# A change to a kernel

A Trainium2 kernel in raw Bass. Each change is traced through the code before it is run; then its result is given, and at the end why.

## The inputs

From the reference program:

~~~python
D_MODEL = 1024
BATCH = 1
SEQ = 512
DEPTH = 2
HEAD_DIM = 64
DIFF_HEADS = 4
DIFF_QK_W = DIFF_HEADS * 2 * HEAD_DIM
DIFF_V_W = DIFF_HEADS * 2 * HEAD_DIM
DIL_HEADS = 8
DIL_W = DIL_HEADS * HEAD_DIM
DIL_PATTERNS = ((128, 1), (512, 4), (2048, 16))
HGRN_HEADS = 4
HGRN_DK = 128
HGRN_DV = 128
HGRN_K_W = HGRN_HEADS * HGRN_DK
HGRN_V_W = HGRN_HEADS * HGRN_DV
HGRN_CHUNK = 64
N_BRANCH = 3
D_FF = 2816
Q_BLOCK = 128
NORM_EPS = 1e-6
N_ALIBI = DIFF_HEADS + DIL_HEADS
ALIBI_A_IDX = (0, 3, 6, 9)
ALIBI_B_IDX = (1, 2, 4, 5, 7, 8, 10, 11)
IN_SIZES = (DIFF_QK_W, DIFF_QK_W, DIFF_V_W, DIL_W, DIL_W, DIL_W,
            HGRN_K_W, HGRN_K_W, HGRN_K_W, HGRN_V_W, HGRN_V_W, N_BRANCH * D_MODEL)
D_IN = sum(IN_SIZES)
kernel_name = "hybrid_diffattn_dilated_hgrn2_gated_encoder"
_drawn_inputs = setup_inputs
def setup_inputs(seed: int = 0) -> dict:
    key = jax.random.key(seed)
    ks = jax.random.split(key, 24)
    f32 = jnp.float32
    dense = lambda k, shape, fan_in: jax.random.normal(k, shape, f32) * fan_in ** -0.5
    gain = lambda k, shape: 1.0 + 0.02 * jax.random.normal(k, shape, f32)
    return {
        "x": jax.random.normal(ks[0], (BATCH, SEQ, D_MODEL), f32),
        "ffn1_norm": gain(ks[1], (DEPTH, D_MODEL)),
        "ffn1_w_gate": dense(ks[2], (DEPTH, D_MODEL, D_FF), D_MODEL),
        "ffn1_w_up": dense(ks[3], (DEPTH, D_MODEL, D_FF), D_MODEL),
        "ffn1_w_down": dense(ks[4], (DEPTH, D_FF, D_MODEL), D_FF),
        "mix_norm": gain(ks[5], (DEPTH, D_MODEL)),
        "w_in": dense(ks[6], (DEPTH, D_MODEL, D_IN), D_MODEL),
        "diff_lambda_q1": 0.1 * jax.random.normal(ks[7], (DEPTH, HEAD_DIM), f32),
        "diff_lambda_k1": 0.1 * jax.random.normal(ks[8], (DEPTH, HEAD_DIM), f32),
        "diff_lambda_q2": 0.1 * jax.random.normal(ks[9], (DEPTH, HEAD_DIM), f32),
        "diff_lambda_k2": 0.1 * jax.random.normal(ks[10], (DEPTH, HEAD_DIM), f32),
        "diff_subln": gain(ks[11], (DEPTH, 2 * HEAD_DIM)),
        "hgrn_lower_bounds": 0.1 * jax.random.normal(ks[12], (DEPTH, HGRN_K_W), f32),
        "hgrn_norm": gain(ks[13], (DEPTH, HGRN_DV)),
        "w_branch_a": dense(ks[14], (DEPTH, DIFF_V_W, D_MODEL), DIFF_V_W),
        "w_branch_b": dense(ks[15], (DEPTH, DIL_W, D_MODEL), DIL_W),
        "w_branch_c": dense(ks[16], (DEPTH, HGRN_V_W, D_MODEL), HGRN_V_W),
        "w_out": dense(ks[17], (DEPTH, D_MODEL, D_MODEL), D_MODEL),
        "ffn2_norm": gain(ks[18], (DEPTH, D_MODEL)),
        "ffn2_w_gate": dense(ks[19], (DEPTH, D_MODEL, D_FF), D_MODEL),
        "ffn2_w_up": dense(ks[20], (DEPTH, D_MODEL, D_FF), D_MODEL),
        "ffn2_w_down": dense(ks[21], (DEPTH, D_FF, D_MODEL), D_FF),
        "final_norm": gain(ks[22], (D_MODEL,)),
    }
def setup_inputs(seed=0):
    import zlib
    import numpy as np
    out = dict(_drawn_inputs(seed))
    spreads = {}
    factors = {'ffn1_norm': 3.486,
     'diff_lambda_q2': 5.358,
     'diff_subln': 17.19,
     'hgrn_norm': 22.664,
     'ffn2_norm': 5.394,
     'final_norm': 7.98,
     'hgrn_lower_bounds': 3.149}
    for name, (base, spread) in spreads.items():
        noise = np.random.default_rng([zlib.crc32(name.encode()), seed]).standard_normal(out[name].shape)
        drawn = base * np.exp(spread * noise) if base else spread * noise
        out[name] = __import__('jax').numpy.asarray(drawn.astype(out[name].dtype))
    for name, factor in factors.items():
        out[name] = (out[name] * factor).astype(out[name].dtype)
    return out
~~~

## The kernel

This version passes the check below. Parts that the changes do not touch are left out, as marked.

~~~python
import concourse.bass as bass
from concourse import mybir
import numpy as np
F32 = mybir.dt.float32
F32R = mybir.dt.float32r
U8 = mybir.dt.uint8
BF16 = mybir.dt.bfloat16
ALU = mybir.AluOpType
ACT = mybir.ActivationFunctionType
AX = mybir.AxisListType
DEPTH, D, SEQ, DFF = 2, 1024, 512, 2816
P = 128
KD = D // P
KF = DFF // P
TT_ = SEQ // P
HALF = KF // 2
BRK = 512 // P
MB = KD + BRK
# ... lines 19 to 22 left out
LEVELS = (32, 16, 8, 4, 2, 1)
# ... lines 24 to 27 left out
GU = (0, 136)
DN = (44, 180)
C_P1 = 60
C_P2 = 68
C_P3 = 96
C_P4 = 112
C_P5 = 120
C_P6 = 128
CH = 196
G_FFN1, G_MIX, G_FFN2, G_SUB, G_HG, LB, OMLB, NLAM, NPAR = 0, 8, 16, 24, 25, 26, 30, 34, 36
def build(nc, xT, wgu, wdn, wproj, wmerge, wout, gains, final_g, lb_raw, lam_in, ident_c, masks_c,
# ... lines 39 to 41 left out
    with ctx:
        def at(name, words, offset, dt=F32):
            return nc.alloc_sbuf_tensor_at(name, [P, words], dt, offset=BASE + offset)
        def tiles(t, n=SEQ):
            return t[:, :].rearrange("p (a n) -> p a n", n=n)
        KB = 1024
        raw = tiles(at("raw", 4 * SLOT, 0), SLOT)
        w_hi = tiles(at("w_hi", 2 * SLOT, 24 * KB, F32R), SLOT)
        w_lo = tiles(at("w_lo", 2 * SLOT, 36 * KB, F32R), SLOT)
        x_hi = tiles(at("x_hi", KD * SEQ, 48 * KB, F32R))
        x_lo = tiles(at("x_lo", KD * SEQ, 64 * KB, F32R))
        HB = 80 * KB
        h = tiles(at("h", KD * SEQ, HB))
        ZB = 96 * KB
        zs = lambda s: ZB + 2 * KB * s
        z = tiles(at("z", 52 * SEQ, ZB))
        CB = zs(52)
        SB = CB + 6 * KB
        mask_f = tiles(at("mask_f", len(LEVELS) * P, zs(40)), P)
        act_hi = tiles(at("act_hi", KF * SEQ, zs(0), F32R))
# ... lines 62 to 68 stand in the diff
        ya_hi = tiles(at("ya_hi", 4 * SEQ, zs(0), F32R))
        ya_lo = tiles(at("ya_lo", 4 * SEQ, zs(5), F32R))
        yc_hi = tiles(at("yc_hi", 4 * SEQ, zs(10), F32R))
        yc_lo = tiles(at("yc_lo", 4 * SEQ, zs(15), F32R))
        yb_hi = tiles(at("yb_hi", 4 * SEQ, zs(24), F32R))
        yb_lo = tiles(at("yb_lo", 4 * SEQ, zs(28), F32R))
        merged = tiles(at("merged", KD * SEQ, zs(44)))
        m_hi = tiles(at("m_hi", KD * SEQ, zs(32), F32R))
        m_lo = tiles(at("m_lo", KD * SEQ, zs(0), F32R))
        o_f = at("o_f", SEQ, zs(20))
        o_sq = at("o_sq", SEQ, zs(21))
        gate_t = at("gate_t", SEQ, zs(22))
        gated = at("gated", SEQ, zs(23))
        S = at("S", 8 * SEQ, HB)[:, :].rearrange("p (m t n) -> p m t n", m=2, n=SEQ)
        pT_a = tiles(at("pT_a", 4 * SEQ, HB + 8 * KB))
        pT_b = [tiles(at(f"pT_b{m}", 4 * SEQ, zs(10 + 5 * m))) for m in range(2)]
        bias = tiles(at("bias", 2 * UW, SB), UW)
        q_hi = at("q_hi", SEQ, SB + 7 * KB, F32R)
        k_hi = at("k_hi", SEQ, SB + 9 * KB, F32R)
        q_lo = {"a": at("q_lo_a", SEQ, SB + 4 * UW, F32R), "b": at("q_lo_b", SEQ, zs(20), F32R)}
        k_lo = {"a": at("k_lo_a", SEQ, zs(23), F32R), "b": at("k_lo_b", SEQ, zs(21), F32R)}
        v_st = at("v_st", SEQ, SB + 11 * KB)
        v_tok = at("v_tok", SEQ, SB + 13 * KB)
        nf = tiles(at("nf", 2 * SEQ, HB))
        kk = tiles(at("kk", 2 * SEQ, HB + 4 * KB))
        ln1 = tiles(at("ln1", 2 * SEQ, HB + 8 * KB))
        gg = tiles(at("gg", 2 * SEQ, HB + 12 * KB))
        xy = [nf, ln1]
        run = tiles(at("run", 2 * SEQ, zs(36)))
        qk64 = tiles(at("qk64", 4 * SEQ, zs(38)))
        k_sum = at("k_sum", SEQ, zs(42))
        og_t = at("og_t", SEQ, zs(43))
        qkl = [tiles(at(f"qkl{b}", 2 * SEQ, zs(44 + 2 * b))) for b in range(2)]
        q_far = tiles(at("q_far", 6 * P, zs(48)), P)
        hq = at("hq", SEQ, zs(50))
        hi_st = at("hi_st", SEQ, zs(51))
        AT_ = at("AT", 5 * SEQ, SB)
        AT = tiles(AT_)
        ATd = tiles(AT_, SEQ + P)[:, :, 0:P]
# ... lines 108 to 111 left out
        ones = at("ones", P, CB + 512)
        masks = tiles(at("masks", len(LEVELS) * SEQ, CB + 1 * KB, U8))
        run_mask = at("run_mask", SEQ, CB + 4 * KB, BF16)
        par2 = at("par2", DEPTH * NPAR, CB + 5 * KB)
        small = at("small", 160, CB + 5 * KB + 320)
        par = small[:, 0:36]
        ms, rt, rs = small[:, 36:40], small[:, 40:44], small[:, 44:48]
        neg_max, p_sum, p_rs, p_c2 = small[:, 48:56], small[:, 56:64], small[:, 64:72], small[:, 72:76]
        lb_h = small[:, 76:78]
        warm = small[:, 78:79]
        tot, ttot = small[:, 80:96], small[:, 96:104]
        fin_g = small[:, 104:112]
# ... lines 124 to 130 stand in the diff
            hg_rt hg_rc hg_bc hg_out out_ready gate_ready m_ready""".split()
        sem = {n: ctx.enter_context(nc.semaphore(n)) for n in names}
        x_in = [ctx.enter_context(nc.semaphore(f"x_in{q}")) for q in range(4)]
        raw_in = [ctx.enter_context(nc.semaphore(f"raw_in{s}")) for s in range(4)]
        att = {b: {n: ctx.enter_context(nc.semaphore(f"{n}_{b}")) for n in
                   "tbl stage qk_split vt vtok sc ttr exp pd tr pt pv osq st ms rt rc bc out".split()} for b in "ab"}
        X = type("Sems", (), sem)
        def loaded(l, base, i, c):
            return ((l * (CH // 4) + i) + ((base + c) // 4 + 1)) * 16
        block = ctx.enter_context(nc.Block())
        @block.sync
        def _(sp):
            for q in range(4):
                sp.dma_start(h[:, 2 * q:2 * q + 2, :], xT.rearrange("(k p) n -> p k n", p=P)[:, 2 * q:2 * q + 2, :])\
                    .then_inc(x_in[q], 16)
            def chunk(l, base, i, c, src, row, words):
                n = l * CH + (base + c) + i * 4
# ... lines 148 to 150 left out
            def ffn(l, s):
                with sp.Fori(0, KF // 2) as i:
                    for c in range(4):
                        chunk(l, GU[s], i, c, wgu, l * 88 + i * 4 + (44 * s + c), D)
                with sp.Fori(0, KD // 2) as i:
                    for c in range(4):
                        chunk(l, DN[s], i, c, wdn, l * 32 + i * 4 + (16 * s + c), HALF * P)
            with sp.Fori(0, DEPTH) as l:
                ffn(l, 0)
                with sp.Fori(0, 9) as i:
                    for c in range(4):
                        chunk(l, C_P1, i, c, wproj, l * 44 + i * 4 + c, D)
                with sp.Fori(0, 4) as i:
                    chunk(l, C_P3, i, 0, wproj, l * 44 + i * 2 + 36, D)
                    chunk(l, C_P3, i, 1, wmerge, l * 24 + i * 2, SLOT)
                    chunk(l, C_P3, i, 2, wproj, l * 44 + i * 2 + 37, D)
                    chunk(l, C_P3, i, 3, wmerge, l * 24 + i * 2 + 1, SLOT)
                with sp.Fori(0, 4) as i:
                    for c in range(4):
                        chunk(l, C_P4, i, c, wmerge, l * 24 + i * 4 + (8 + c), SLOT)
                with sp.Fori(0, 2) as i:
                    for c in range(4):
                        chunk(l, C_P6, i, c, wout, l * 8 + i * 4 + c, D)
                ffn(l, 1)
            for k in range(KD):
                sp.wait_ge(X.out_ready, k + 1)
                sp.dma_start(out[k * P:(k + 1) * P, :], h_out[:, k, :]).then_inc(X.out_done, 16)
            sp.wait_ge(X.out_done, 16 * KD)
        @block.gpsimd
        def _(pool):
            pool.sem_inc(X.lo_done, 4)
            def split(l, base, i, c, words):
                n = l * CH + (base + c) + i * 4
                pool.wait_ge(raw_in[c], loaded(l, base, i, c))
                pool.wait_ge(X.chunk_done, n + 1)
                pool.nop(nofuse=True)
                w, hi, lo = raw[:, c, 0:words], w_hi[:, c % 2, 0:words], w_lo[:, c % 2, 0:words]
# ... lines 188 to 205 stand in the diff
                with pool.Fori(0, 4) as i:
                    for c in range(4):
                        split(l, C_P4, i, c, SLOT)
                with pool.Fori(0, 2) as i:
                    for c in range(4):
                        split(l, C_P6, i, c, D)
                ffn(l, 1)
        @block.tensor
        def _(pe):
            pe.sem_inc(X.chunk_done, 2)
            for b in "ab":
                pe.sem_inc(att[b]["sc"], 1)
            mm = nc.tensor.matmul
            def block_products(dst, c, blocks, xh, xl, start, stop):
                for b, k in blocks:
                    w1, w2 = w_hi[:, c % 2, b * P:(b + 1) * P], w_lo[:, c % 2, b * P:(b + 1) * P]
                    first, last = start and b == blocks[0][0], stop and b == blocks[-1][0]
                    mm(dst[:, :], w1, xh(k), start=first, stop=False)
                    mm(dst[:, :], w1, xl(k), start=False, stop=False)
                    m = mm(dst[:, :], w2, xh(k), start=False, stop=last)
                return m
            def weights(l, base, i, c, lag):
                n = l * CH + (base + c) + i * 4
                pe.wait_ge(X.lo_done, n + 5)
                if lag:
                    pe.wait_ge(X.prod_taken, n + 5 - lag)
            def phase_start(l, base):
                pe.wait_ge(X.prod_taken, l * CH + base + 4)
                pe.nop(nofuse=True)
            xh, xl = (lambda k: x_hi[:, k, :]), (lambda k: x_lo[:, k, :])
            def product(l, base, i, c, dst, lag=4):
                weights(l, base, i, c, lag)
                block_products(dst, c, [(k, k) for k in range(KD)], xh, xl, True, True)\
                    .then_inc(X.chunk_done, 1)
# ... lines 240 to 246 stand in the diff
                weights(l, base, i, c, 2)
                block_products(dst, c, [(k, k) for k in range(KD)], xh, xl, True, True)
            def branch_product(c, dst, yh, yl):
                block_products(dst, c, [(KD + k, k) for k in range(BRK)],
                               lambda k: yh[:, k, :], lambda k: yl[:, k, :], True, True)\
                    .then_inc(X.chunk_done, 1)
            def token_sums(sq, dst):
                for t in range(TT_):
                    m = mm(dst[:, t:t + 1], sq[:, t * P:(t + 1) * P], ones[:, 0:1], start=True, stop=True)
                return m
            def spread(dst):
                for t in range(TT_):
                    m = mm(dst[:, t * P:(t + 1) * P], rs[:, t:t + 1].broadcast_to([P, P]), ident[:, :],
                           start=True, stop=True)
                return m
            def norm(nu):
                pe.wait_ge(X.sq_added, nu * KD + KD)
                token_sums(sq_sum, bank[7]).then_inc(X.n_stat, 1)
                pe.wait_ge(X.n_rc, nu + 1)
                spread(bank[6]).then_inc(X.n_bc, 1)
            def ffn(l, s):
                phase_start(l, GU[s])
# ... lines 269 to 275 stand in the diff
                    for c in range(4):
                        weights(l, DN[s], i, c, 0 if c % 2 else 4)
                        pe.wait_ge(X.act_ready, l * 44 + (22 * s + (HALF, KF)[c % 2]))
                        block_products(bank[c - c % 2], c, [(k, (c % 2) * HALF + k) for k in range(HALF)],
# ... lines 280 to 285 left out
            def scores(b, u):
# ... lines 287 to 291 left out
                for g in range(8):
# ... lines 293 to 296 left out
                    q = slice(t * P, (t + 1) * P)
                    dst = bank[4 + g % 2][:, :]
                    mm(dst, q_hi[r, q], k_hi[r, :], start=True, stop=False)
                    mm(dst, q_hi[r, q], k_lo[b][r, :], start=False, stop=False)
                    mm(dst, q_lo[b][r, q], k_hi[r, :], start=False, stop=True).then_inc(a["sc"], 1)
            pe.wait_ge(X.const_in, 32)
            pe.wait_ge(X.pre_lam, 1)
            mm(bank[7][:, 0:4], ones[0:64, :], lamp[0:64, 8:12], start=True, stop=True).then_inc(X.pre_exp, 1)
            with pe.Fori(0, DEPTH) as l:
                norm(l * 3)
# ... lines 307 to 313 stand in the diff
                def level(u, n, lhs, rhs):
                    pe.wait_ge(X.lev_taken, u * 8 + (n + 1))
                    b = bank[4 + n % 2]
                    for t in range(TT_):
                        m = mm(b[:, sl(t)], lhs[:, sl(t)], rhs[:, sl(t)], start=True, stop=True)
                    m.then_inc(X.lev_mm, 1)
                def head(i, last):
# ... lines 321 to 326 left out
                    for t in range(TT_):
                        a, b = slice(t * P, t * P + CS), slice(t * P + CS, (t + 1) * P)
                        mm(bank[5][0:CS, b], qk64[:, 2, a], qk64[:, 0, b], start=True, stop=True)
                        m = mm(bank[5][CS:P, a], qk64[:, 3, b], qk64[:, 1, a], start=True, stop=True)
# ... lines 331 to 336 left out
                    for a in range(4):
                        if a >= 2:
                            pe.wait_ge(X.od_taken, u * 4 + (a - 1))
                        for b in range(4):
                            if a != b:
                                rhs = q_far[:, far[a, b], :] if (a, b) in far else qk64[:, int(a > b), sl(b)]
                                m = mm(bank[6 + a % 2][:, sl(b)], qk64[:, 2 + int(a > b), sl(a)], rhs,
# ... lines 344 to 347 left out
                    for j in range(len(LEVELS)):
# ... lines 349 to 354 left out
                    for a in range(4):
                        m = mm(bank[6][:, :], i_tok[:, sl(a)], AT[:, a, :], start=(a == 0), stop=(a == 3))
# ... lines 357 to 362 left out
                        product(l, C_P2, i * 2, c, bank[c % 4])
                    pe.wait_ge(X.hg_rc, u + 1)
                    spread(bank[7]).then_inc(X.hg_bc, 1)
                with pe.Fori(0, 3) as i:
# ... lines 367 to 373 stand in the diff
                    scores("a", u)
                    gate_product(l, C_P3, i, 1, bank[2])
                    pe.wait_ge(X.hg_out, l * 4 + 4 + 1)
                    branch_product(1, bank[3], yc_hi, yc_lo)
                    pe.wait_ge(A["vtok"], u + 1)
                    for t in range(TT_):
# ... lines 380 to 383 left out
                    product(l, C_P3, i, 2, bank[1], lag=2)
                    pe.wait_ge(A["pt"], u * 4 + 4)
                    for k in range(TT_):
                        m = mm(bank[4][:, :], v_tok[:, k * P:(k + 1) * P], pT_a[:, k, :],
                               start=(k == 0), stop=(k == TT_ - 1))
                    m.then_inc(A["pv"], 1)
                    gate_product(l, C_P3, i, 3, bank[2])
                    pe.wait_ge(A["osq"], u + 1)
                    token_sums(o_sq, bank[5]).then_inc(A["st"], 1)
                    branch_product(3, bank[3], yc_hi, yc_lo)
# ... lines 394 to 400 stand in the diff
                        gate_product(l, C_P4, i, 2 * r, bank[0])
                        scores("b", u)
                        pe.wait_ge(A["out"], l * 4 + 4 + 1)
                        branch_product(2 * r, bank[1], ya_hi, ya_lo)
                        gate_product(l, C_P4, i, 2 * r + 1, bank[2])
# ... lines 406 to 413 left out
                        for m_ in range(2):
                            pe.wait_ge(B["pt"], u * 8 + 4 * (m_ + 1))
                            for k in range(TT_):
                                m = mm(bank[4][64 * m_:64 * m_ + 64, :],
# ... lines 418 to 433 stand in the diff
                                               lambda k: m_lo[:, k, :], k == 0, k == KD - 1)
                        m.then_inc(X.chunk_done, 1)
                norm(l * 3 + 2)
                ffn(l, 1)
            norm(DEPTH * 3)
        @block.scalar
        def _(act):
            A_ = nc.scalar.activation
            act.dma_start(par2[:, :].rearrange("p (l c) -> p l c", l=DEPTH)[:, :, 0:26], gains[:, :, :])\
                .then_inc(X.par_in, 16)
            act.dma_start(lbr, lb_raw[:, :]).then_inc(X.par_in, 16)
            act.dma_start(lamp[0:64, 0:8], lam_in[:, :]).then_inc(X.par_in, 16)
# ... lines 446 to 469 stand in the diff
                        n = l * CH + (GU[s] + 2 * v) + i * 4
                        act.wait_ge(X.chunk_done, n + 3)
                        act.wait_ge(X.prod_taken, n + 2)
                        A_(silu_g[:, v, :], bank[2 * v][:, :], ACT.Silu).then_inc(X.silu_done, 1)
            def take(l, base, i, c, slot):
                n = l * CH + (base + c) + i * 4
                act.wait_ge(X.chunk_done, n + 3)
                act.nop(nofuse=True)
                A_(z[:, bass.ds(slot, 1), :].rearrange("p a n -> p (a n)"), bank[c % 4][:, :], ACT.Copy)\
                    .then_inc(X.prod_taken, 1)
            def gate(l, base, i, c, b, count):
                n = l * CH + (base + c) + i * 4
                act.wait_ge(X.chunk_done, n + 3)
                act.wait_ge(X.gate_done, count + 1)
                A_(gate_t[:, :], bank[b][:, :], ACT.Tanh, scale=0.5).then_inc(X.gate_ready, 1)
            def stage(dst, slot):
                return A_(dst[:, :], z[:, bass.ds(slot, 1), :].rearrange("p a n -> p (a n)"), ACT.Copy)
            def attention_in(a, u, tables, qkv):
# ... lines 488 to 492 left out
                act.nop(nofuse=True)
# ... lines 494 to 497 left out
                A_(v_tok[:, :], bank[6][:, :], ACT.Copy).then_inc(a["vtok"], 1)
                for g in range(8):
                    act.wait_ge(a["ttr"], u * 8 + (g + 1) + 1)
                    A_(S[:, g // 4, g % 4, :], S[:, g // 4, g % 4, :], ACT.Exp, bias=neg_max[:, g:g + 1],
                       scale=-1.0, accum_out=p_sum[:, g:g + 1]).then_inc(a["exp"], 1)
            def p_columns(a, u, n, g, dst):
                t = g % 4
# ... lines 505 to 517 stand in the diff
                    A_(xy[j % 2][:, :, :], xy[j % 2][:, :, :], ACT.Exp).then_inc(X.lv_exp, 1)
                def head_start(i, u, taken):
                    act.wait_ge(X.prod_taken, taken)
                    act.wait_ge(X.lv_mul, u * 6 + 1)
                    act.nop(nofuse=True)
                    stage(hq, i + 10)
                    stage(hi_st, i + 15)
                    act.drain().then_inc(X.hg_stage, 1)
                    act.wait_ge(X.hg_nf, u + 1)
                    A_(kk[:, :, :], nf[:, :, :], ACT.Exp)
                    act.drain()
# ... lines 529 to 537 stand in the diff
                    act.drain().then_inc(X.hg_e, 1)
                    lv(u, 0)
                    lv(u, 1)
                def head(i, last):
                    u = l * 4 + i
                    act.wait_ge(X.hg_it, u + 1)
                    A_(i_tok[:, :], bank[6][:, :], ACT.Copy).then_inc(X.hg_itok, 1)
                    take(l, C_P2, i * 2, 0, i + 1)
                    for a in range(4):
# ... lines 547 to 549 left out
                        for lo_, hi_ in ((0, a), (a + 1, 4)):
                            if hi_ > lo_:
                                A_(AT[:, a, lo_ * P:hi_ * P], bank[6 + a % 2][:, lo_ * P:hi_ * P], ACT.Copy)
# ... lines 553 to 561 left out
                    act.nop(nofuse=True)
                    A_(og_t[:, :], z[:, bass.ds(i + 20, 1), :].rearrange("p a n -> p (a n)"), ACT.Tanh, scale=0.5)\
# ... lines 564 to 568 left out
                    A_(ho_sq[:, :], bank[6][:, :], ACT.Square)
                    A_(ho_f[:, :], bank[6][:, :], ACT.Copy)
                    act.drain().then_inc(X.hg_sq, 1)
                    if not last:
                        head_exps(u + 1)
                        take(l, C_P2, i * 2, 5, i + 25)
                    act.wait_ge(X.hg_ms, u + 1)
                    A_(rt, ms, ACT.Sqrt).then_inc(X.hg_rt, 1)
# ... lines 577 to 581 left out
                for c in range(4):
                    take(l, C_P1, 0, c, 5 * c)
                head_start(0, l * 4, l * CH + (C_P1 + 4 + 4))
                for c in range(4, 6):
                    take(l, C_P1, 0, c, 20 + 4 * (c - 4))
                head_exps(l * 4)
                for c in range(6, 8):
                    take(l, C_P1, 0, c, 20 + 4 * (c - 4))
                with act.Fori(0, 3) as i:
# ... lines 591 to 594 left out
                act.wait_ge(X.prod_taken, l * CH + (C_P3 + 4))
                act.nop(nofuse=True)
                with act.Fori(0, 4) as i:
                    u = l * 4 + i
                    attention_in(A, u, [i], (i + 24, i + 28, i + 32))
                    gate(l, C_P3, i, 1, 2, l * 24 + i * 2)
                    act.wait_ge(A["pd"], u * 4 + 4)
                    for t in range(TT_):
                        p_columns(A, u, 4, t, pT_a)
                    act.wait_ge(A["pv"], u + 1)
                    A_(o_sq[:, :], bank[4][:, :], ACT.Square)
                    A_(o_f[:, :], bank[4][:, :], ACT.Copy)
                    act.drain().then_inc(A["osq"], 1)
                    act.wait_ge(A["ms"], u + 1)
                    A_(rt, ms, ACT.Sqrt).then_inc(A["rt"], 1)
                    gate(l, C_P3, i, 3, 2, l * 24 + i * 2 + 1)
                B = att["b"]
                act.wait_ge(A["out"], l * 4 + 4 + 1)
                act.wait_ge(X.prod_taken, l * CH + (C_P4 + 4))
                act.nop(nofuse=True)
                with act.Fori(0, 2) as i:
                    for r in range(2):
# ... lines 617 to 620 left out
                        gate(l, C_P4, i, 2 * r, 0, l * 24 + i * 4 + (8 + 2 * r))
                        for g in range(8):
                            p_columns(B, u, 8, g, pT_b[g // 4])
                        gate(l, C_P4, i, 2 * r + 1, 2, l * 24 + i * 4 + (9 + 2 * r))
                act.wait_ge(B["out"], l * 4 + 4 + 1)
                act.wait_ge(X.h_saved, l * 16 + 16)
                act.dma_start(h[:, :, :], h_save.rearrange("(k p) n -> p k n", p=P)).then_inc(X.h_back, 16)
# ... lines 628 to 637 stand in the diff
            dve.sem_inc(X.prod_taken, 4)
            dve.sem_inc(X.lev_taken, 2)
            for s in (X.hg_out, X.lv_mul, X.gate_done, att["a"]["ttr"], att["a"]["out"], att["b"]["ttr"], att["b"]["out"]):
# ... lines 641 to 646 stand in the diff
            dve.drain().then_inc(X.pre_lam, 1)
            V.memset(run_mask[:, :].rearrange("p (c t) -> p c t", t=CS)[:, :, 0:1], 0.0)
            V.tensor_tensor(lbt[:, 8:12], lbr[:, 0:4], lbr[:, 4:8], ALU.max)
            dve.drain()
# ... lines 651 to 656 stand in the diff
            dve.drain()
            V.reciprocal(lbt[:, 8:12], lbt[:, 8:12])
            dve.drain()
            for l in range(DEPTH):
# ... lines 661 to 664 left out
                else:
                    V.tensor_tensor(par2[:, p0 + LB:p0 + LB + 4], lbt[:, 4:8], lbt[:, 8:12], ALU.mult)
                V.tensor_scalar(par2[:, p0 + NLAM:p0 + NLAM + 1], lamp[:, 16 + l:17 + l], -lam_init, None, ALU.add)
# ... lines 668 to 672 left out
            for l in range(DEPTH):
                p0 = l * NPAR
                V.tensor_scalar(par2[:, p0 + OMLB:p0 + OMLB + 4], par2[:, p0 + LB:p0 + LB + 4],
                                -1.0, 1.0, ALU.mult, ALU.add)
# ... lines 677 to 698 stand in the diff
                dve.wait_ge(rt_in, nu + 1)
                V.reciprocal(rs, rt).then_inc(done_rc, 1)
            def norm(nu, g0):
                inverse_rms(D, bank[7], X.n_ms, X.n_rt, X.n_rc, nu, X.n_stat)
# ... lines 703 to 713 stand in the diff
                with dve.Fori(0, KF // 2) as i:
                    for v in range(2):
                        n = l * CH + (GU[s] + 2 * v + 1) + i * 4
                        f = i * 2 + v
# ... lines 718 to 725 left out
                        V.tensor_tensor(lo, act_f[:, v, :], hi.bitcast(F32), ALU.subtract)
                        dve.drain().then_inc(X.act_ready, 1)
                V.memset(sq_sum[:, :], 0.0)
                dve.drain()
                with dve.Fori(0, KD // 2) as i:
                    for v in range(2):
# ... lines 732 to 734 left out
                        V.scalar_tensor_tensor(hj, bank[2 * v][:, :], 0.5, hj, ALU.mult, ALU.add)\
                            .then_inc(X.h_upd, 1)
                        dve.drain().then_inc(X.prod_taken, 2)
                        add_square(v, l * 24 + i * 2 + (8 + 16 * s + v))
            def take(l, base, i, c, b, slot):
                n = l * CH + (base + c) + i * 4
                dve.wait_ge(X.chunk_done, n + 3)
                dve.nop(nofuse=True)
                V.tensor_copy(z[:, bass.ds(slot, 1), :].rearrange("p a n -> p (a n)"), bank[b][:, :])\
                    .then_inc(X.prod_taken, 1)
            def gated_sum(l, base, i, c, b, count, j, how):
                dve.wait_ge(X.gate_ready, count + 1)
                dve.wait_ge(X.chunk_done, l * CH + (base + c + 3) + i * 4)
                mj = merged[:, bass.ds(j, 1), :].rearrange("p a n -> p (a n)")
                dst = mj if how == "first" else gated[:, :]
                V.scalar_tensor_tensor(dst, gate_t[:, :], 1.0, bank[b][:, :], ALU.add, ALU.mult)
                dve.drain().then_inc(X.prod_taken, 1)
                if how == "first":
                    dve.sem_inc(X.gate_done, 1)
                    return
                V.tensor_tensor(mj if how == "more" else gated[:, :], gated[:, :], mj, ALU.add)
                dve.drain().then_inc(X.gate_done, 1)
                if how == "last":
                    mh = m_hi[:, bass.ds(j, 1), :].rearrange("p a n -> p (a n)")
                    ml = m_lo[:, bass.ds(j, 1), :].rearrange("p a n -> p (a n)")
                    V.tensor_scalar(mh, gated[:, :], 0.5, None, ALU.mult)
                    dve.drain()
                    V.scalar_tensor_tensor(ml, gated[:, :], 0.5, mh.bitcast(F32), ALU.mult, ALU.subtract)
                    dve.drain().then_inc(X.m_ready, 1)
            def row_max(b, u, tables, slots):
                a = att[b]
                dve.wait_ge(a["stage"], u + 1)
                dve.nop(nofuse=True)
                V.tensor_tensor(q_lo[b][:, :], tile_of(z, slots[0]), q_hi[:, :].bitcast(F32), ALU.subtract)
                V.tensor_tensor(k_lo[b][:, :], tile_of(z, slots[1]), k_hi[:, :].bitcast(F32), ALU.subtract)
                dve.drain().then_inc(a["qk_split"], 1)
                dve.wait_ge(a["tbl"], (u + 1) * (16 * tables))
                for g in range(8):
                    m, t = divmod(g, 4)
                    dve.wait_ge(a["sc"], u * 8 + (g + 1) + 1)
                    dve.nop(nofuse=True)
                    V.tensor_tensor_reduce(out=S[:, m, t, :], in0=bank[4 + g % 2][:, :],
                                           in1=bias[:, m if tables == 2 else 0, 384 - t * P:384 - t * P + SEQ],
                                           scale=-SCALE, scalar=3.0e38, op0=ALU.add, op1=ALU.min,
# ... lines 779 to 783 left out
            def split(hi, lo, src):
                V.tensor_copy(hi, src)
                dve.drain()
                V.tensor_tensor(lo, src, hi.bitcast(F32), ALU.subtract)
            tile_of = lambda t, j: t[:, bass.ds(j, 1), :].rearrange("p a n -> p (a n)")
            with dve.Fori(0, DEPTH) as l:
                V.tensor_copy(par, par2[:, bass.ds(l * NPAR, NPAR)])
                dve.drain()
                norm(l * 3, G_FFN1)
                ffn(l, 0)
                norm(l * 3 + 1, G_MIX)
                dve.wait_ge(X.h_saved, l * 16 + 16)
                dve.nop(nofuse=True)
# ... lines 797 to 867 left out
                def head(i, last):
# ... lines 869 to 878 left out
                    for row, outer, d in ((0, 1, 0), (2, 0, 0), (1, 0, 1), (3, 1, 1)):
                        t_in = tot[:, 8 * d:8 * d + 8].rearrange("p (a s) -> p a s", s=2)[:, :, 1 - outer:2 - outer]
                        v = r4(qk64[:, row, :])[:, :, outer, :]
                        V.tensor_tensor(v, v, t_in.broadcast_to([P, TT_, CS]), ALU.mult)
# ... lines 883 to 892 left out
                    for j in range(len(LEVELS)):
                        level_mul(u, j)
                        if j + 2 < len(LEVELS):
# ... lines 896 to 898 left out
                    level_take(u, len(LEVELS) - 1)
# ... lines 900 to 902 left out
                    V.scalar_tensor_tensor(og_t[:, :], og_t[:, :], 1.0, tile_of(z, i + 20), ALU.add, ALU.mult)
# ... lines 904 to 907 left out
                    V.scalar_tensor_tensor(ho_f[:, :], ho_f[:, :], par[:, G_HG:G_HG + 1], bank[7][:, :],
# ... lines 909 to 912 left out
                    split(tile_of(yc_hi, i), tile_of(yc_lo, i), ho_f[:, :])
                    dve.drain().then_inc(X.hg_out, 1)
                head_gates(0, l * 4, l * CH + (C_P1 + 2 + 4))
                head_decays(l * 4)
                with dve.Fori(0, 3) as i:
# ... lines 918 to 920 left out
                with dve.Fori(0, 4) as i:
                    u = l * 4 + i
                    row_max("a", u, 1, (i + 24, i + 28))
                    V.tensor_scalar(p_c2, p_rs[:, 4:8], par[:, NLAM:NLAM + 1], None, ALU.mult)
                    for t in range(TT_):
                        V.tensor_scalar(S[:, 0, t, :], S[:, 0, t, :], p_rs[:, t:t + 1], None, ALU.mult)
                    dve.drain()
                    for t in range(TT_):
                        V.scalar_tensor_tensor(S[:, 0, t, :], S[:, 1, t, :], p_c2[:, t:t + 1], S[:, 0, t, :],
                                               ALU.mult, ALU.add).then_inc(A["pd"], 1)
                    take(l, C_P3, i, 0, 0, i + 36)
                    gated_sum(l, C_P3, i, 1, 3, l * 24 + i * 2, i * 2, "first")
                    take(l, C_P3, i, 2, 1, i + 40)
                    inverse_rms(P, bank[5], A["ms"], A["rt"], A["rc"], u, A["st"])
                    gated_sum(l, C_P3, i, 3, 3, l * 24 + i * 2 + 1, i * 2 + 1, "first")
                    dve.wait_ge(A["bc"], u + 1)
                    V.scalar_tensor_tensor(o_f[:, :], o_f[:, :], par[:, G_SUB:G_SUB + 1], bank[7][:, :],
                                           ALU.mult, ALU.mult)
                    dve.drain()
                    split(tile_of(ya_hi, i), tile_of(ya_lo, i), o_f[:, :])
                    dve.drain().then_inc(A["out"], 1)
                B = att["b"]
                with dve.Fori(0, 2) as i:
                    for r in range(2):
                        u = l * 4 + i * 2 + r
                        p = i * 2 + r
                        row_max("b", u, 2, (p * 5 + 4, p + 36))
                        for g in range(8):
# ... lines 949 to 958 stand in the diff
                V.memset(sq_sum[:, :], 0.0)
                dve.drain()
                dve.wait_ge(X.h_back, l * 16 + 16)
                dve.nop(nofuse=True)
                with dve.Fori(0, 2) as i:
                    for c in range(4):
                        dve.wait_ge(X.chunk_done, l * CH + (C_P6 + c + 3) + i * 4)
                        hj = tile_of(h, i * 4 + c)
                        V.tensor_tensor(hj, bank[c][:, :], hj, ALU.add).then_inc(X.h_upd, 1)
                        dve.drain().then_inc(X.prod_taken, 1)
                        add_square(c % 2, l * 24 + i * 4 + (16 + c))
                norm(l * 3 + 2, G_FFN2)
                ffn(l, 1)
            nu = DEPTH * 3
            inverse_rms(D, bank[7], X.n_ms, X.n_rt, X.n_rc, nu, X.n_stat)
            dve.wait_ge(X.n_bc, nu + 1)
            for k in range(KD):
# ... lines 976 to 991 left out
def level_masks():
    s, t = np.arange(P)[:, None], np.arange(P)[None, :]
    rows = [((s // (2 * m) == t // (2 * m)) & (s // m != t // m)) for m in LEVELS]
    return np.concatenate(rows, axis=1).astype(np.float32)
def kernel(**inputs):
# ... lines 997 to 1013 left out
    for l in range(DEPTH):
        for f in ("ffn1", "ffn2"):
            g = chunks(a[f + "_w_gate"][l], slice(None))
            u = chunks(a[f + "_w_up"][l], slice(None))
            gu.append(np.stack([g, u], axis=1).reshape(-1, P, D))
            d = blocks(a[f + "_w_down"][l], slice(None)).reshape(KD, P, 2, HALF * P).transpose(0, 2, 1, 3)
            dn.append(d.reshape(-1, P, HALF * P))
        proj.append(chunks(a["w_in"][l], order))
        gates = chunks(a["w_in"][l], slice(44, 68)).reshape(3, KD, P, D)
# ... lines 1023 to 1025 left out
    per_p = lambda v: v.reshape(DEPTH, -1, P).transpose(2, 0, 1)
# ... lines 1027 to 1029 left out
    arrays = {
        "xT": a["x"][0].T, "wgu": np.concatenate(gu), "wdn": np.concatenate(dn),
        "wproj": np.concatenate(proj), "wmerge": np.concatenate(mrg), "wout": np.concatenate(wo),
        "gains": gains, "final_g": a["final_norm"].reshape(KD, P).T,
        "lb_raw": per_p(a["hgrn_lower_bounds"]).reshape(P, -1), "lam_in": lam_in,
        "ident": np.eye(P, dtype=np.float32), "masks": level_masks(), "bias": alibi_tables(),
# ... lines 1036 to 1040 left out
    h_save = nc.dram_tensor("h_save", (D, SEQ), F32, kind="Internal").ap()
    out = nc.dram_tensor("out_T", (D, SEQ), F32, kind="ExternalOutput").ap()
# ... lines 1043 to 1045 left out
~~~

## The check

Each version is built for the chip and then run in the instruction-level simulator with its race detector on. The run must end, and the outputs must be finite and agree with the reference within bounds. A version can fail by a data race, a semaphore race, a deadlock, NaN or inf, wrong values, a read of memory that it has not written, or a refusal by the build. The simulator fills memory that was never written with NaN and refuses most reads of bytes that still belong to an earlier tile. The race detector takes semaphore waits and drains, with what follows from them, as order. Queue order serves between TensorE's matmuls and transposes, except in the row-tile case below; on another engine it does not order a compute instruction's write after an earlier compute instruction's read, whatever the distance. It also counts as data races, when nothing orders them, two engines on one PSUM bank and 32-partition quadrant, reads included; two matmuls from different row tiles of one tiling mode into one bank and quadrant; and two Pool instructions in which different Q7 cores both read or both write the same 16 partitions, the cores being counted from each operand's start partition. A wait on an engine's compute instruction covers its earlier compute instructions. Most reads of SBUF or PSUM bytes last written under another tensor's name are refused, padding included.

## Change 1, to the kernel above

~~~diff
--- before.py
+++ after.py
@@ -62,7 +62,7 @@
         act_lo = tiles(at("act_lo", KF * SEQ, zs(22), F32R))
         silu_g = tiles(at("silu_g", 2 * SEQ, zs(44)))
         act_f = tiles(at("act_f", 2 * SEQ, zs(46)))
-        x_f = tiles(at("x_f", 2 * SEQ, zs(48)))
+        x_f = tiles(at("x_f", 4 * SEQ, zs(48)))
         h_out = tiles(at("h_out", KD * SEQ, SB))
         h_sq = tiles(at("h_sq", 2 * SEQ, SB + 10 * KB))
         sq_sum = at("sq_sum", SEQ, SB + 14 * KB)
@@ -124,7 +124,7 @@
         lbr, lbt, lamp = small[:, 112:120], small[:, 120:132], small[:, 132:152]
         bank = [ctx.enter_context(nc.psum_tensor(f"bank{b}", [P, SEQ], F32)) for b in range(8)]
         names = """par_in sq_added const_in lo_done chunk_done prod_taken silu_done act_ready h_upd
-            sq_ready n_stat n_ms n_rt n_rc n_bc xf_ready xhi_ready xn_ready h_saved h_back out_done
+            sq_ready xn_odd n_stat n_ms n_rt n_rc n_bc xf_ready xhi_ready xn_ready h_saved h_back out_done
             pre_lam pre_exp par_ready gate_done
             hg_stage hg_it hg_itok hg_nf hg_ln hg_ar hg_kexp hg_rem hg_e hg_q64 hg_q128
             hg_og lv_sub lv_exp lv_mul lev_mm lev_taken od_mm od_taken hg_pv hg_sq hg_st hg_ms
@@ -188,18 +188,31 @@
                 nc.gpsimd.tensor_scalar(hi, w, 1.0, 0.0, ALU.mult, ALU.add)
                 pool.drain()
                 nc.gpsimd.tensor_tensor(lo, w, hi.bitcast(F32), ALU.subtract).then_inc(X.lo_done, 1)
+            def low_halves(nx):
+                for k in range(1, KD, 2):
+                    pool.wait_ge(X.xhi_ready, nx * KD + (k + 1))
+                    pool.nop(nofuse=True)
+                    nc.gpsimd.tensor_tensor(x_lo[:, k, :], x_f[:, k % 4, :], x_hi[:, k, :].bitcast(F32), ALU.subtract)\
+                        .then_inc(X.xn_odd, 1)
+            def first_splits(l, base, nx):
+                for c in range(4):
+                    if c == 2:
+                        low_halves(nx)
+                    split(l, base, 0, c, D)
             def ffn(l, s):
-                with pool.Fori(0, KF // 2) as i:
-                    for c in range(4):
-                        split(l, GU[s], i, c, D)
+                first_splits(l, GU[s], l * 3 + 2 * s)
+                with pool.Fori(0, KF // 2 - 1) as i:
+                    for c in range(4):
+                        split(l, GU[s] + 4, i, c, D)
                 with pool.Fori(0, KD // 2) as i:
                     for c in range(4):
                         split(l, DN[s], i, c, HALF * P)
             with pool.Fori(0, DEPTH) as l:
                 ffn(l, 0)
-                with pool.Fori(0, 9) as i:
-                    for c in range(4):
-                        split(l, C_P1, i, c, D)
+                first_splits(l, C_P1, l * 3 + 1)
+                with pool.Fori(0, 8) as i:
+                    for c in range(4):
+                        split(l, C_P1 + 4, i, c, D)
                 with pool.Fori(0, 4) as i:
                     for c in range(4):
                         split(l, C_P3, i, c, SLOT if c % 2 else D)
@@ -240,7 +253,10 @@
             def first_product(l, base, i, normed):
                 weights(l, base, i, 0, 4)
                 for k in range(KD):
-                    pe.wait_ge(X.xn_ready, normed + (k + 1))
+                    if k % 2:
+                        pe.wait_ge(X.xn_odd, normed + (k + 1) // 2)
+                    else:
+                        pe.wait_ge(X.xn_ready, normed + (k // 2 + 1))
                     m = block_products(bank[0], 0, [(k, k)], xh, xl, k == 0, k == KD - 1)
                 m.then_inc(X.chunk_done, 1)
             def gate_product(l, base, i, c, dst):
@@ -269,7 +285,7 @@
                 with pe.Fori(0, KF // 2) as i:
                     for c in range(4):
                         if c == 0:
-                            first_product(l, GU[s], i, l * 24 + 16 * s)
+                            first_product(l, GU[s], i, l * 12 + 8 * s)
                         else:
                             product(l, GU[s], i, c, bank[c])
                 with pe.Fori(0, KD // 2) as i:
@@ -307,7 +323,7 @@
                 ffn(l, 0)
                 norm(l * 3 + 1)
                 phase_start(l, C_P1)
-                first_product(l, C_P1, 0, l * 24 + 8)
+                first_product(l, C_P1, 0, l * 12 + 4)
                 for c in range(1, 8):
                     product(l, C_P1, 0, c, bank[c % 4])
                 sl = lambda t: slice(t * P, (t + 1) * P)
@@ -367,7 +383,6 @@
                     head(i, False)
                 head(3, True)
                 A = att["a"]
-                phase_start(l, C_P3)
                 with pe.Fori(0, 4) as i:
                     u = l * 4 + i
                     product(l, C_P3, i, 0, bank[0], lag=2)
@@ -394,7 +409,6 @@
                     pe.wait_ge(A["rc"], u + 1)
                     spread(bank[7]).then_inc(A["bc"], 1)
                 B = att["b"]
-                phase_start(l, C_P4)
                 with pe.Fori(0, 2) as i:
                     for r in range(2):
                         u = l * 4 + i * 2 + r
@@ -418,16 +432,14 @@
                                        v_tok[:, k * P + 64 * m_:k * P + 64 * m_ + 64], pT_b[m_][:, k, :],
                                        start=(k == 0), stop=(k == TT_ - 1))
                         m.then_inc(B["pv"], 1)
-                phase_start(l, C_P5)
                 with pe.Fori(0, 2) as i:
                     for c in range(4):
                         gate_product(l, C_P5, i, c, bank[2 * (c % 2)])
                         pe.wait_ge(B["out"], l * 4 + 4 + 1)
                         branch_product(c, bank[2 * (c % 2) + 1], yb_hi, yb_lo)
-                phase_start(l, C_P6)
                 with pe.Fori(0, 2) as i:
                     for c in range(4):
-                        weights(l, C_P6, i, c, 4)
+                        weights(l, C_P6, i, c, (2, 4, 3, 4)[c])
                         for k in range(KD):
                             pe.wait_ge(X.m_ready, l * KD + (k + 1))
                             m = block_products(bank[c], c, [(k, k)], lambda k: m_hi[:, k, :],
@@ -446,24 +458,20 @@
             act.dma_start(small[:, 104:112], final_g[:, :]).then_inc(X.par_in, 16)
             act.dma_start(ident[:, :], ident_c[:, :]).then_inc(X.const_in, 16)
             act.dma_start(mask_f[:, :, :], masks_c.rearrange("p (j n) -> p j n", n=P)).then_inc(X.const_in, 16)
-            act.wait_ge(X.pre_exp, 1)
-            act.wait_ge(X.pre_lam, 2)
-            A_(lamp[:, 12:16], bank[7][:, 0:4], ACT.Exp)
-            A_(lbt[:, 0:8], lbr, ACT.Exp)
-            act.drain().then_inc(X.pre_exp, 1)
-            def norm(nu):
+            def squares(nu):
                 for k in range(KD):
                     act.wait_ge(X.h_upd, nu * KD + (k + 1))
                     if k >= 2:
                         act.wait_ge(X.sq_added, nu * KD + (k - 1))
                     A_(h_sq[:, k % 2, :], h[:, k, :], ACT.Square).then_inc(X.sq_ready, 1)
+            def root(nu):
                 A_(warm, ones[:, 0:1], ACT.Sqrt)
                 act.wait_ge(X.n_ms, nu + 1)
                 A_(rt, ms, ACT.Sqrt).then_inc(X.n_rt, 1)
             def halves(nx):
                 for k in range(KD):
                     act.wait_ge(X.xf_ready, nx * KD + (k + 1))
-                    A_(x_hi[:, k, :], x_f[:, k % 2, :], ACT.Copy).then_inc(X.xhi_ready, 1)
+                    A_(x_hi[:, k, :], x_f[:, k % 4, :], ACT.Copy).then_inc(X.xhi_ready, 1)
             def ffn(l, s):
                 with act.Fori(0, KF // 2) as i:
                     for v in range(2):
@@ -505,13 +513,21 @@
                 act.wait_ge(a["tr"], u * n + (g + 1))
                 A_(dst[:, :, t * P:(t + 1) * P], bank[6 + g % 2][:, :].rearrange("p (k n) -> p k n", n=P),
                    ACT.Copy).then_inc(a["pt"], 1)
+            squares(0)
+            act.wait_ge(X.pre_exp, 1)
+            act.wait_ge(X.pre_lam, 2)
+            A_(lamp[:, 12:16], bank[7][:, 0:4], ACT.Exp)
+            A_(lbt[:, 0:8], lbr, ACT.Exp)
+            act.drain().then_inc(X.pre_exp, 1)
             with act.Fori(0, DEPTH) as l:
-                norm(l * 3)
+                root(l * 3)
                 halves(l * 3)
                 ffn(l, 0)
-                norm(l * 3 + 1)
+                squares(l * 3 + 1)
+                root(l * 3 + 1)
                 halves(l * 3 + 1)
-                act.wait_ge(X.xn_ready, l * 24 + 16)
+                act.wait_ge(X.xn_ready, l * 12 + 8)
+                act.wait_ge(X.xf_ready, l * 24 + 16)
                 act.dma_start(h_save.rearrange("(k p) n -> p k n", p=P), h[:, :, :]).then_inc(X.h_saved, 16)
                 def lv(u, j):
                     act.wait_ge(X.lv_sub, u * 6 + (j + 1))
@@ -529,9 +545,9 @@
                     A_(ln1[:, :, :], kk[:, :, :], ACT.Ln, bias=1.0)
                     A_(gg[:, :, :], kk[:, :, :], ACT.Ln, bias=1.0, scale=lb_h[:, 0:1])
                     act.drain().then_inc(X.hg_ln, 1)
+                def head_exps(u):
                     act.wait_ge(X.hg_ar, u + 1)
                     A_(kk[:, :, :], nf[:, :, :], ACT.Exp).then_inc(X.hg_kexp, 1)
-                def head_exps(u):
                     act.wait_ge(X.hg_rem, u + 1)
                     A_(qk64[:, 0:2, :], run[:, :, :], ACT.Exp)
                     A_(qk64[:, 2:4, :], qk64[:, 2:4, :], ACT.Exp)
@@ -628,10 +644,12 @@
                 with act.Fori(0, 2) as i:
                     for c in range(4):
                         gate(l, C_P5, i, c, 2 * (c % 2), l * 24 + i * 4 + (16 + c))
-                norm(l * 3 + 2)
+                squares(l * 3 + 2)
+                root(l * 3 + 2)
                 halves(l * 3 + 2)
                 ffn(l, 1)
-            norm(DEPTH * 3)
+                squares(l * 3 + 3)
+            root(DEPTH * 3)
         @block.vector
         def _(dve):
             V = nc.vector
@@ -641,6 +659,17 @@
                 dve.sem_inc(s, 1)
             V.memset(ones[:, :], 1.0)
             V.memset(run_mask[:, :], 1.0)
+            V.memset(sq_sum[:, :], 0.0)
+            dve.drain()
+            def add_square(v, tile):
+                dve.wait_ge(X.sq_ready, tile + 1)
+                V.tensor_tensor(sq_sum[:, :], h_sq[:, v, :], sq_sum[:, :], ALU.add)
+                dve.drain().then_inc(X.sq_added, 1)
+            for k in range(KD):
+                if k % 2 == 0:
+                    dve.wait_ge(x_in[k // 2], 16)
+                    dve.sem_inc(X.h_upd, 2)
+                add_square(k % 2, k)
             dve.wait_ge(X.par_in, 64)
             V.tensor_tensor(lamp[0:64, 8:10], lamp[0:64, 0:2], lamp[0:64, 2:4], ALU.mult)
             V.tensor_tensor(lamp[0:64, 10:12], lamp[0:64, 4:6], lamp[0:64, 6:8], ALU.mult)
@@ -651,6 +680,10 @@
             V.tensor_tensor(lbr[:, 0:4], lbr[:, 0:4], lbt[:, 8:12], ALU.subtract)
             V.tensor_tensor(lbr[:, 4:8], lbr[:, 4:8], lbt[:, 8:12], ALU.subtract)
             dve.drain().then_inc(X.pre_lam, 1)
+            dve.wait_ge(X.const_in, 32)
+            V.tensor_copy(masks[:, :, :].rearrange("p j (a n) -> p j a n", n=P),
+                          mask_f[:, :, :].rearrange("p j (a n) -> p j a n", a=1)
+                          .broadcast_to([P, len(LEVELS), TT_, P]))
             dve.wait_ge(X.pre_exp, 2)
             V.tensor_tensor(lbt[:, 8:12], lbt[:, 0:4], lbt[:, 4:8], ALU.add)
             V.tensor_tensor(lamp[:, 16:18], lamp[:, 14:16], lamp[:, 12:14], ALU.subtract)
@@ -677,22 +710,6 @@
             V.memset(par2[:, NLAM + 1:NLAM + 2], 0.0)
             V.memset(par2[:, NPAR + NLAM + 1:NPAR + NLAM + 2], 0.0)
             dve.drain()
-            V.memset(sq_sum[:, :], 0.0)
-            dve.drain()
-            def add_square(v, tile):
-                dve.wait_ge(X.sq_ready, tile + 1)
-                V.tensor_tensor(sq_sum[:, :], h_sq[:, v, :], sq_sum[:, :], ALU.add)
-                dve.drain().then_inc(X.sq_added, 1)
-            for k in range(KD):
-                if k % 2 == 0:
-                    dve.wait_ge(x_in[k // 2], 16)
-                    dve.sem_inc(X.h_upd, 2)
-                add_square(k % 2, k)
-                if k % 2 == 1 and k < KD - 1:
-                    dve.wait_ge(X.const_in, 32)
-                    V.tensor_copy(masks[:, k - 1:k + 1, :].rearrange("p j (a n) -> p j a n", n=P),
-                                  mask_f[:, k - 1:k + 1, :].rearrange("p j (a n) -> p j a n", a=1)
-                                  .broadcast_to([P, 2, TT_, P]))
             def inverse_rms(width, stat, done_ms, rt_in, done_rc, nu, ready):
                 dve.wait_ge(ready, nu + 1)
                 V.tensor_scalar(ms, stat[:, 0:4], 1.0 / width, EPS, ALU.mult, ALU.add).then_inc(done_ms, 1)
@@ -703,11 +720,13 @@
                 dve.wait_ge(X.n_bc, nu + 1)
                 for k in range(KD + 1):
                     if k < KD:
-                        V.scalar_tensor_tensor(x_f[:, k % 2, :], h[:, k, :], par[:, g0 + k:g0 + k + 1],
+                        if k in (5, 7):
+                            dve.wait_ge(X.xn_odd, nu * 4 + (k - 3) // 2)
+                        V.scalar_tensor_tensor(x_f[:, k % 4, :], h[:, k, :], par[:, g0 + k:g0 + k + 1],
                                                bank[6][:, :], ALU.mult, ALU.mult).then_inc(X.xf_ready, 1)
-                    if k >= 1:
+                    if k % 2:
                         dve.wait_ge(X.xhi_ready, nu * KD + k)
-                        V.tensor_tensor(x_lo[:, k - 1, :], x_f[:, (k - 1) % 2, :],
+                        V.tensor_tensor(x_lo[:, k - 1, :], x_f[:, (k - 1) % 4, :],
                                         x_hi[:, k - 1, :].bitcast(F32), ALU.subtract)
                         dve.drain().then_inc(X.xn_ready, 1)
             def ffn(l, s):
@@ -949,10 +968,10 @@
                             V.tensor_scalar(S[:, g // 4, g % 4, :], S[:, g // 4, g % 4, :], p_rs[:, g:g + 1],
                                             None, ALU.mult).then_inc(B["pd"], 1)
                         gated_sum(l, C_P4, i, 2 * r, 1, l * 24 + i * 4 + (8 + 2 * r), i * 4 + 2 * r, "more")
+                        gated_sum(l, C_P4, i, 2 * r + 1, 3, l * 24 + i * 4 + (9 + 2 * r), i * 4 + 2 * r + 1, "more")
                         dve.wait_ge(B["pv"], u + 1)
                         split(tile_of(yb_hi, i * 2 + r), tile_of(yb_lo, i * 2 + r), bank[4][:, :])
                         dve.drain().then_inc(B["out"], 1)
-                        gated_sum(l, C_P4, i, 2 * r + 1, 3, l * 24 + i * 4 + (9 + 2 * r), i * 4 + 2 * r + 1, "more")
                 with dve.Fori(0, 2) as i:
                     for c in range(4):
                         gated_sum(l, C_P5, i, c, 2 * (c % 2) + 1, l * 24 + i * 4 + (16 + c), i * 4 + c, "last")
~~~

### Trace

1. The diff, in order.
 - `x_f` grows from 2 to 4 tiles at `zs(48)`.
 - A new semaphore, `xn_odd`, is added.
 - Pool: `low_halves` writes odd `x_lo` tiles, `first_splits` peels trip 0, and the Fori counts drop by one.
 - PE: `first_product` waits on `xn_odd` or `xn_ready`, with new bases. Four `phase_start` calls go, and the C_P6 lags become (2, 4, 3, 4).
 - ScalarE: `norm` becomes `squares` plus `root`. `squares(0)` moves before the preamble Exp. The `h_save` wait changes, and the `hg_ar` Exp moves into `head_exps`.
 - VectorE: the `sq_sum` memset and the eight `add_square` calls move ahead of the lambda work. `masks` is made in one copy. The norm loop splits by parity, and a `gated_sum` in C_P4 moves before the `pv` wait.

2. `x_f` space. It covers slots 48 to 51, and `z` has 52 slots, so it ends exactly at `CB = zs(52)`. It now shares bytes with `hq` (50) and `hi_st` (51). Could `stage(hi_st, ...)` overwrite tile 3 while Pool still reads it for k = 7? ScalarE first waits `prod_taken >= l * CH + (C_P1 + 4 + 4)`. That needs products which follow `first_product`, and `first_product` waits for `xn_odd` at `normed + 4`. Pool's last read is therefore finished. Closed.

3. `xn_odd` counts. One norm gives 4 increments. The bases `l * 12 + 8 * s` and `l * 12 + 4` are 4 times nu for nu = 3l, 3l+2 and 3l+1. With nu = 0, k = 1, 3, 5, 7 wait for 1, 2, 3, 4; k = 0, 2, 4, 6 wait for `xn_ready` 1 to 4. Both semaphores are incremented by a single engine, so no second source can meet a wait.

4. `x_f` reuse inside a norm. k = 4 rewrites tile 0: VectorE's read at k = 1 was drained, and `xhi_ready` covers ScalarE's read. k = 5 rewrites tile 1 after `xn_odd >= nu * 4 + 1`, Pool's read for k = 1. k = 7 waits for `nu * 4 + 2`, the read for k = 3. k = 6 rewrites tile 2 after the drain at k = 3. Every read of the four tiles precedes its overwrite.

5. Could Pool hang? `first_splits` does c = 0 and c = 1, then `low_halves`, then c = 2. Split c = 2 needs chunk 0 consumed, which needs `xn_odd`, and that has already been given by then. `low_halves` needs only `xhi_ready`, which comes from ScalarE and VectorE. VectorE at k = 5 needs Pool's k = 1, and Pool needs `xhi_ready` 2, which comes from x_f tile 1. There is no cycle. Trip counts: 4 + 10 * 4 = 44 and 4 + 8 * 4 = 36, the old totals.

6. Removed `phase_start` calls. C_P6: chunk 128 on bank 0 with lag 2 waits for chunk 126, the user of banks 0 and 1. Chunk 129 on bank 1 follows that same wait. Chunk 130 on bank 2 with lag 3 waits for 127. In C_P4, chunk 112 on banks 0 and 1 waits for chunk 110, and chunk 113 on banks 2 and 3 waits for 111. `gated_sum` itself waits for `gate_ready`, so ScalarE's gate read is covered too. These close for the printed banks.

7. The start. The PE lines are `pe.wait_ge(X.const_in, 32)`, `pe.wait_ge(X.pre_lam, 1)`, then `mm(bank[7][:, 0:4], ones[0:64, :], lamp[0:64, 8:12], ...)` with `pre_exp` + 1. The loop opens directly with `norm(l * 3)`: `pe.wait_ge(X.sq_added, nu * KD + KD)` and `token_sums(sq_sum, bank[7])`. `token_sums` writes `dst[:, t:t + 1]` for t = 0 to 3, that is columns 0 to 3 of bank 7. ScalarE reads exactly these with `A_(lamp[:, 12:16], bank[7][:, 0:4], ACT.Exp)`. Question: what keeps the second write after that read?

8. In the old code the eight `add_square` calls stood after `dve.wait_ge(X.pre_exp, 2)`, and ScalarE's drain after the Exp gave the second `pre_exp`. `sq_added >= 8` therefore implied that the read was done. In the new code all eight run before `dve.wait_ge(X.par_in, 64)`, so before the first `pre_lam`. When PE passes `pre_lam >= 1`, `sq_added` is already 8 and the norm wait holds nothing.

9. Looking for another order. PE waits on nothing from ScalarE between the `mm` and `token_sums`; `phase_start` comes later, inside `ffn`. ScalarE waits for `pre_exp >= 1` (only the lambda matmul) and for `pre_lam >= 2`, after two further VectorE steps. Neither involves `token_sums`. `sq_added` does depend on ScalarE's `squares(0)`, but those instructions precede the Exp in its stream and do not cover it. The read and the write are thus unordered, on all four quadrants of one bank. The Trainium skill's PSUM page says that a TensorE write and a ScalarE read on one bank and quadrant must be guarded by a semaphore. On the natural timing the write even comes first: Exp would read token sums of squares, in the hundreds or more, so an overflow may follow as a consequence.

10. The rest of the preamble. `squares(0)` waits for `h_upd`, raised by VectorE after `x_in`, and `add_square` waits for `sq_ready`, so they alternate without a cycle. `ones` and `sq_sum` are memset and drained first. The single `masks` copy waits for `const_in` 32 and keeps the old rank, with later drains before `act_lo` reuses `mask_f`'s bytes.

11. `squares` runs with nu 0, then 3l+1, 3l+2, 3l+3, and the last `root` is nu 6; each matches `h_upd` and `sq_added`. The moved `hg_ar` Exp stays before the `hg_rem` Exps in the same stream.

12. Weighing: bank 7 is met in the first microseconds, is unordered on every schedule, and precedes any bad value it causes. The forecast is a data race between `token_sums` of norm 0 and ScalarE's Exp of the lambda sums.

Verdict before the run: it fails with a data race (chance of passing: 4 in 100).

### Result

The version failed with a data race.

~~~text
PsumBankConflict: PSUM bank conflict (core 0): Activation READ(bank7) and the earlier PE WRITE(bank7) both use PSUM bank 7, partitions 0-31, and nothing orders them: the earlier instruction is PE instruction #5 and engine Activation is only synchronized with PE instructions through #1.
Prior Instruction I-1422 :  PE Matmult out=[dt.float32@bank7_set+3:[[512, 128], [1, 1]]] in=[dt.float32@ones_109_set:[[128, 128], [1, 1]], dt.float32@sq_sum_64_set+384:[[512, 128], [1, 128]]] start_tensor_calc=True stop_tensor_calc=True tile_size=(128, 128) tile_position=(0, 0)  update:S[n_stat]++1
Current Instruction I-4217 : ACT Activation wait:S[pre_lam]>=2 out=[dt.float32@small_113_set+144:[[160, 128], [1, 4]]] in=[dt.float32@bank7_set:[[512, 128], [1, 4]], 0, 1, 0] func=ActivationFunctionType.Exp 
~~~

## Trying a fix

Step 9 found this. PE instruction #1 is the lambda matmul; #5, with `update:S[n_stat]++1`, is the last `token_sums` product of norm 0. The Activation `Exp`, waiting for `pre_lam` 2, is unordered with #5. PE needs `pre_exp` 2, ScalarE's drained release, before `norm`.

~~~diff
--- before.py
+++ after.py
@@ -319,4 +319,5 @@
             pe.wait_ge(X.pre_lam, 1)
             mm(bank[7][:, 0:4], ones[0:64, :], lamp[0:64, 8:12], start=True, stop=True).then_inc(X.pre_exp, 1)
+            pe.wait_ge(X.pre_exp, 2)
             with pe.Fori(0, DEPTH) as l:
                 norm(l * 3)
~~~

The first `pre_exp` increment is PE's and the second follows ScalarE's drain after both Exps, so the wait orders the bank 7 read before `token_sums`. No cycle appears: ScalarE needs only the lambda matmul and `pre_lam` 2, which VectorE gives before its own `pre_exp` wait. The remaining risk is a hidden second fault, perhaps around the moved `hg_ar` Exp or `gated_sum`, where neighbouring lines are left out. Chance of passing: 85 in 100.

The patched version passed the check.

The run confirms that `pe.wait_ge(X.pre_exp, 2)` closes the race and that the check reports no second fault around the moved `hg_ar` Exp and `gated_sum`, whose neighbouring lines are left out here; the patched version was not run on a chip. The try's "ScalarE needs only the lambda matmul and `pre_lam` 2" is too narrow: `squares(0)` stands before the Exps in that stream and waits for `h_upd` and `sq_added`. VectorE gives both before its first `pre_lam` without waiting for PE, so there is still no cycle. The patch cures the fault. It gives up the overlap of norm 0's `token_sums` with both preamble Exps, since `pre_exp` 2 follows the `lbt` Exp as well. The early `squares(0)` and `add_square` calls stay.

## Why change 1 failed

Accesses by two engines to one PSUM bank and quadrant need an order: the message applies that rule, and the Trainium skill's PSUM page states the same. Before the change, the eight `add_square` calls stood behind `dve.wait_ge(X.pre_exp, 2)`, so `sq_added` 8 implied that the Exp's read was over. The change moved these calls ahead of that wait, and nothing took over the order.

A run on a chip could go wrong too: that page reports an error and wrong reads on overlap, and without overlap the Exp can read sums of squares in place of the lambda products (not run).

The trace in hindsight. The forecast of the trace was right, and steps 7 to 9 decided it. The message confirms the pair of accesses and that the write came first.

Step 9's "two further VectorE steps" is a loose count: between the first and second `pre_lam` stand four compute instructions, the `run_mask` memset, the max and two subtracts. The finding does not depend on it.

Step 6 treats the removed `phase_start` calls of C_P4 and C_P6 only; C_P3 and C_P5 were left unexamined. C_P5 does close: chunk 120 waits for 118, the last user of banks 0 and 1, and chunk 121 for 119, the last user of banks 2 and 3. The products before C_P3 stand partly in left-out lines of `head`. The patched version keeps all four removals and passed the check, so that doubt, like those of steps 2 to 5, 10 and 11, is settled for the simulator.

To carry over. When work is moved ahead of a wait, list which later accesses that wait ordered through the moved semaphore counts; here `sq_added` had carried the order between ScalarE's read of bank 7 and PE's next write there.
